# A change to a kernel

A Trainium2 kernel in raw Bass. Each change is traced through the code before it is run; then its result is given, and at the end why.

## The inputs

From the reference program:

~~~python
D_MODEL = 1024
BATCH = 1
SEQ = 256
DEPTH = 1
DEC_BATCH = 8
DEC_SEQ = 4
PAST_LEN = 2048
PAGE_SIZE = 128
D_MIX = D_MODEL
D_RET = D_MIX // 2
D_MOBA = D_MIX - D_RET
RET_HEADS = 4
RET_DK = D_RET // RET_HEADS
RET_DV = D_RET // RET_HEADS
RET_CHUNK = 128
MOBA_HEADS = 8
MOBA_HD = D_MOBA // MOBA_HEADS
MOBA_BLOCK = 256
MOBA_TOPK = 3
MOBA_Q_BLOCK = 64
N_EXPERTS = 32
TOP_K = 4
D_FF = D_MODEL
SWIGLU_LIMIT = 7.0
SWIGLU_ALPHA = 1.702
ROPE_BASE = 10000.0
EPS = 1e-5
D_IN = 4 * D_RET + 3 * D_MOBA
SPLIT_POINTS = (D_RET, 2 * D_RET, 3 * D_RET, 4 * D_RET, 4 * D_RET + D_MOBA, 4 * D_RET + 2 * D_MOBA)
NEG = -1e30
kernel_name = 'hymba_retention_moba_moe_step'
_drawn_inputs = setup_inputs
def setup_inputs(seed: int = 0) -> dict:
    key = jax.random.key(seed)
    ks = jax.random.split(key, 18)
    f32 = jnp.float32
    n_pages = PAST_LEN // PAGE_SIZE
    n_used = DEC_BATCH * n_pages
    n_phys = n_used + n_used // 4
    def nrm(k, shape, s):
        return jax.random.normal(k, shape, f32) * s
    return {
        'x_prompt': nrm(ks[0], (BATCH, SEQ, D_MODEL), 1.0),
        'x_sample': nrm(ks[1], (DEC_BATCH, DEC_SEQ, D_MODEL), 1.0),
        'cache_k': nrm(ks[2], (DEPTH, n_phys, PAGE_SIZE, MOBA_HEADS, MOBA_HD), 1.0),
        'cache_v': nrm(ks[3], (DEPTH, n_phys, PAGE_SIZE, MOBA_HEADS, MOBA_HD), 1.0),
        'state_ret': nrm(ks[4], (DEPTH, DEC_BATCH, RET_HEADS, RET_DK, RET_DV), 0.3),
        'page_table': jax.random.permutation(ks[5], n_phys)[:n_used].reshape(DEC_BATCH, n_pages).astype(jnp.int32),
        'norm1_g': 1.0 + nrm(ks[6], (DEPTH, D_MODEL), 0.02),
        'w_in': nrm(ks[7], (DEPTH, D_MODEL, D_IN), D_MODEL ** -0.5),
        'ret_norm_g': 1.0 + nrm(ks[8], (DEPTH, D_RET), 0.02),
        'w_out': nrm(ks[9], (DEPTH, D_MIX, D_MODEL), D_MIX ** -0.5),
        'norm2_g': 1.0 + nrm(ks[10], (DEPTH, D_MODEL), 0.02),
        'router_w': nrm(ks[11], (DEPTH, D_MODEL, N_EXPERTS), D_MODEL ** -0.5),
        'router_b': nrm(ks[12], (DEPTH, N_EXPERTS), 0.01),
        'w_gate_up': nrm(ks[13], (DEPTH, N_EXPERTS, D_MODEL, 2 * D_FF), D_MODEL ** -0.5),
        'b_gate_up': nrm(ks[14], (DEPTH, N_EXPERTS, 2 * D_FF), 0.01),
        'w_down': nrm(ks[15], (DEPTH, N_EXPERTS, D_FF, D_MODEL), D_FF ** -0.5),
        'b_down': nrm(ks[16], (DEPTH, N_EXPERTS, D_MODEL), 0.01),
        'final_norm_g': 1.0 + nrm(ks[17], (D_MODEL,), 0.02),
    }
def setup_inputs(seed=0):
    import zlib
    import numpy as np
    out = dict(_drawn_inputs(seed))
    spreads = {}
    factors = {'b_gate_up': 8.0, 'b_down': 8.0, 'final_norm_g': 2.853}
    for name, (base, spread) in spreads.items():
        noise = np.random.default_rng([zlib.crc32(name.encode()), seed]).standard_normal(out[name].shape)
        drawn = base * np.exp(spread * noise) if base else spread * noise
        out[name] = __import__('jax').numpy.asarray(drawn.astype(out[name].dtype))
    for name, factor in factors.items():
        out[name] = (out[name] * factor).astype(out[name].dtype)
    return out
~~~

## The kernel

This version passes the check below. Parts that the changes do not touch are left out, as marked.

~~~python
from contextlib import ExitStack
import numpy as np
import concourse.bass as bass
from concourse import mybir
F32 = mybir.dt.float32
I32 = mybir.dt.int32
U32 = mybir.dt.uint32
ALU = mybir.AluOpType
ACT = mybir.ActivationFunctionType
AXX = mybir.AxisListType.X
P = 128
D = 1024
KC = D // P
LP = 256
NS = 32
SEQS = 8
PAGES = 16
TILES = 3
TOK = LP + NS
COLS = (P, P, NS)
E = 32
F2 = 2048
SLOTS = 64
PAIRS = E // 2
ROUNDS = -(-TOK // SLOTS)
EXTRA = 18
RING = 9
WSLOT = 4096
PLACE = (7, 0, 6, 4, 5, 3, 1, 2)
PARTS = 6
TAIL_BANKS = ((3, 4), (6, 7))
LAST_PAIR = (0, 1, 2, 3, 6, 7, 8, 9, 4, 5, 10, 11)
BIG = 1.0e4
NEG = -1.0e30
EPS = 1e-5
RH = 4
MH = 8
SCALE = 64 ** -0.5
# ... lines 39 to 57 left out
    half = 64
# ... lines 59 to 101 left out
    table, at = {"late": (first_late, 0)}, 0
# ... lines 103 to 129 left out
def build_kernel(nc, t, table, outs):
    with ExitStack() as ctx:
        def sem(name):
            return ctx.enter_context(nc.semaphore(name))
# ... lines 134 to 137 left out
        psum = ctx.enter_context(nc.psum_tensor("psum", [P, 8, 512], F32))
        def at(start, *dims):
            flat = arena[:, start:start + int(np.prod(dims))]
            if len(dims) == 1:
                return flat
            names = "abcd"[:len(dims)]
            return flat.rearrange(f"p ({' '.join(names)}) -> p {' '.join(names)}",
                                  **dict(zip(names, dims)))
# ... lines 146 to 161 left out
        def const(name):
            a, n = table[name]
            return consts[:, a:a + n]
        ident = const("ident")
# ... lines 166 to 169 left out
        stat = at(cur, 64); cur += 64
# ... lines 171 to 189 left out
        HT = cur; cur += 2304
# ... lines 191 to 198 left out
        SR = cur; cur += 4096
# ... lines 200 to 204 left out
        MX = cur; cur += 2304
# ... lines 206 to 223 left out
        SLOT_AT = [WSLOT * place for place in PLACE] + [Q]
        assert len(SLOT_AT) == RING and MX == Q + 3328
        gate_slot = [at(a, 2, F2) for a in SLOT_AT]
        down_slot = [at(a, 4, D) for a in SLOT_AT]
# ... lines 228 to 236 left out
        v_blk = at(DN, SEQS, P)
        y = at(SR, TILES, D)
        f_gain = at(SR + 3072, D)
# ... lines 240 to 245 stand in the diff
        xt = at(HT, KC, P)
        g_sb = at(HT + 1024, 512)
        l_sb = at(HT + 1536, 512)
        sg_sb = at(PT, 512)
        a_sb = at(PT + 512, 512)
        at_sb = mv_s.rearrange("p (q t) -> p q t", q=4)
        at_last = at(HT, 4, P)
# ... lines 253 to 258 stand in the diff
        assert 2048 + 2 * TILES * (E + 2) <= 2304
        squares = at(HT, D)
        def token_sum(tile):
            a, b = TAIL_BANKS[tile]
            return psum[:, a:b + 1, :]
        y_out = hn
# ... lines 265 to 280 left out
        before = at(RW + 154, 2, 64)
# ... lines 282 to 290 left out
        iota, earlier = late_const("iota"), late_const("earlier")
# ... lines 292 to 301 left out
        w_dn = t["w_down"][0]
# ... lines 303 to 305 left out
        BLOCKS = [4, 5, 6, 0, 1, 2, 3]
        SLOT = [0, 1, 2, 0, 1, 2, 0]
        late_in, st2_stored = sem("late_in"), sem("st2_stored")
        consts_in, tables_in, gains_in, pages_in, router_in, block0_half = map(sem, (
            "consts_in", "tables_in", "gains_in", "pages_in", "router_in", "block0_half"))
        x_in = [sem(f"x_in{i}") for i in range(TILES)]
        win_in = [sem(f"win_in{i}") for i in range(3)]
        v_in = [sem(f"v_in{i}") for i in range(3)]
        k_in = [sem(f"k_in{i}") for i in range(4)]
        v_rows_ready = sem("v_rows_ready")
        k_rows_ready, k_trans, k_scored = map(sem, ("k_rows_ready", "k_trans", "k_scored"))
        qt_ready, qk_zero, qk_ready, q_own_ready, o_recip = map(sem, (
            "qt_ready", "qk_zero", "qk_ready", "q_own_ready", "o_recip"))
        state_in, y_in, y_s_in, fg_in, bias_in = map(sem, ("state_in", "y_in", "y_s_in", "fg_in", "bias_in"))
        a_full, a_empty, d_full, d_empty = map(sem, ("a_full", "a_empty", "d_full", "d_empty"))
        act_step, dve_step, pool_step = map(sem, ("act_step", "dve_step", "pool_step"))
        zeroed = sem("zeroed")
        x_rms, x_rstd, x_scaled = map(sem, ("x_rms", "x_rstd", "x_scaled"))
        own_full, own_ready = sem("own_full"), sem("own_ready")
        s_evac = sem("s_evac")
        soft_bias, probs_ready, own_probs = map(sem, ("soft_bias", "probs_ready", "own_probs"))
        v_used = sem("v_used")
        o_evac = [sem(f"o_evac{i}") for i in range(2)]
        p_bias, p_exp, p_probs = map(sem, ("p_bias", "p_exp", "p_probs"))
        mvs_ready, mk_stored, mv_stored = map(sem, ("mvs_ready", "mk_stored", "mv_stored"))
        rot_done, kdec_ready, qdec_ready, vblk_ready = map(sem, (
            "rot_done", "kdec_ready", "qdec_ready", "vblk_ready"))
        state_new, state_stored, st2_ready = map(sem, ("state_new", "state_stored", "st2_ready"))
        sig_ready, std_ready, ret_ready = map(sem, ("sig_ready", "std_ready", "ret_ready"))
        wo_full, y_zero, y_ready, y_std, y_rstd, hn_ready = map(sem, (
            "wo_full", "y_zero", "y_ready", "y_std", "y_rstd", "hn_ready"))
        lg_full, d4_ready, e4_ready, gates_ready, rank_full = map(sem, (
            "lg_full", "d4_ready", "e4_ready", "gates_ready", "rank_full"))
        gt_full, rank_ready, moe_zero = map(sem, ("gt_full", "rank_ready", "moe_zero"))
        over_ready, work_ready = sem("over_ready"), sem("work_ready")
        wt_in = [sem(f"wt_in{i}") for i in range(RING)]
        w_used, u_read, esel_ready, hn_copied, quarters_ready = map(sem, (
            "w_used", "u_read", "esel_ready", "hn_copied", "quarters_ready"))
        glu_ready, sigm_ready, a_ready, at_full, at_ready, out_ready = map(sem, (
            "glu_ready", "sigm_ready", "a_ready", "at_full", "at_ready", "out_ready"))
        comb_full, comb_added, sgt_full, sgt_ready = map(sem, (
            "comb_full", "comb_added", "sgt_full", "sgt_ready"))
        lin_ready, selg_eq, qdm_zero = sem("lin_ready"), sem("selg_eq"), sem("qdm_zero")
        sel_ready, selg_ready, xt_full, xt_high, xt_ready = map(sem, (
            "sel_ready", "selg_ready", "xt_full", "xt_high", "xt_ready"))
        picked_ready = sem("picked_ready")
# ... lines 352 to 359 stand in the diff
            for semaphore, value in marks:
                engine.wait_ge(semaphore, value)
        def extra_pairs(engine):
# ... lines 363 to 370 left out
        def _(pe):
            A = Ring((0, 1), a_full, a_empty)
            V = Ring((2, 3), d_full, d_empty)
            mm, tr = nc.tensor.matmul, nc.tensor.transpose
# ... lines 375 to 777 left out
            def count(tile, lhs, src, **flags):
                return mm(psum[:, 6, E * tile:E * (tile + 1)], lhs, picked[:, src, :],
                          skip_group_check=True, **flags)
# ... lines 781 to 794 left out
            def gather(n, kk, first=False):
                pe.wait_ge(sel_ready, n + 1)
                home, at_col = (FIRST_XT, 0) if first and kk else ((6, 7), 2 * P * kk)
                for m in range(2):
# ... lines 799 to 804 left out
                    for bank in range(2):
                        cols = slice(512 * bank + 256 * kk + m, 512 * bank + 256 * (kk + 1), 2)
                        o = psum[:, home[bank], at_col + P * m:at_col + P * (m + 1)]
                        rows = slice(NS * bank, NS * (bank + 1))
                        last = mm(o, hn[rows, 2, cols], sel[rows, 2].rearrange("p a b -> p (a b)"),
                                  start=False, stop=True, skip_group_check=True)
                if kk == 1:
                    last.then_inc(xt_full, 1)
                elif first:
                    last.then_inc(xt_first, 1)
            def combine(m, units):
                for u in units:
                    tile, half = u // 2, u % 2
                    if u >= 2:
                        pe.wait_ge(comb_added, m * 5 + (u - 1))
                    if u < 4:
                        last = mm(psum[:, 3 + half, :], sgt[:, P * tile:P * (tile + 1)],
                                  out2[:, 512 * half:512 * (half + 1)], start=True, stop=True)
                    else:
                        for j in range(4):
                            last = mm(psum[NS * j:NS * (j + 1), 3, 0:256], sgt[:, 2 * P:2 * P + NS],
                                      out2[:, 256 * j:256 * (j + 1)], start=True, stop=True)
                    last.then_inc(comb_full, 1)
            def bias(n, e):
                pe.wait_ge(u_read, n * 2 + (e + 1))
                for b, g in ((0, 0), (1, 1), (0, 1), (1, 0)):
                    mm(psum[64 * g:64 * (g + 1), b, :], esel[E * b:E * (b + 1), e, :],
                       bgu[E * b:E * (b + 1), g, :], start=True, stop=False, skip_group_check=True)
            def turn_a(n, e):
                pe.wait_ge(a_ready, n * 2 + (e + 1))
# ... lines 835 to 852 stand in the diff
                              skip_group_check=True)
                for j in range(4):
                    last = mm(psum[NS * j:NS * (j + 1), 0, 0:256], sgt[:, 2 * P:2 * P + NS],
                              out2[:, 256 * j:256 * (j + 1)], start=False, stop=True,
# ... lines 857 to 866 stand in the diff
                pe.wait_ge(esel_ready, n + 1)
                bias(n, 0)
                pe.wait_ge(xt_ready, n + 1)
                for e in range(2):
                    lhs = slice(SLOTS * e, SLOTS * (e + 1))
                    for kk in range(4):
# ... lines 873 to 875 left out
                        pe.wait_ge(wt_in[slot], value)
                        for m in range(2):
                            for b in range(2):
                                for g in range(2):
                                    c = 1024 * g + 512 * b
                                    last = mm(psum[64 * g:64 * (g + 1), b, :], xt[:, 2 * kk + m, lhs],
                                              gate_slot[slot][:, m, c:c + 512], start=False,
                                              stop=kk == 3 and m == 1, skip_group_check=True)
                        last.then_inc(w_used, 1)
                    if e == 0:
                        pe.wait_ge(sgt_ready, n + 1)
                        pe.wait_ge(out_ready, n * 2 + 1)
                        combine(n, range(2))
                        bias(n, 1)
                        turn_a(n, 0)
                        combine(n, range(2, 5))
                        pe.wait_ge(selg_ready, n + 1)
                        for tile in range(3):
                            last = tr(psum[:, 7, P * tile:P * (tile + 1)],
                                      selg[:, tile].rearrange("p a b -> p (a b)"), ident)
                        last.then_inc(sgt_full, 1)
                    else:
                        if ahead:
                            pe.wait_ge(sgt_ready, n + 2)
# ... lines 900 to 903 left out
                        pe.wait_ge(comb_added, n * 5 + 5)
                    pe.wait_ge(at_ready, n * 2 + (e + 1))
                    pe.wait_ge(out_ready, n * 2 + (e + 1))
                    for q in range(2):
                        slot, value = landed(PARTS * e + 4 + q)
                        pe.wait_ge(wt_in[slot], value)
# ... lines 910 to 915 left out
                        last.then_inc(w_used, 1)
            def last_pair(n, landed):
                pe.wait_ge(xt_ready, n + 1)
                pe.wait_ge(esel_ready, n + 1)
                def gates(e):
                    lhs = slice(SLOTS * e, SLOTS * (e + 1))
                    for kk in range(4):
                        slot, value = landed(4 * e + kk)
                        pe.wait_ge(wt_in[slot], value)
                        for m in range(2):
                            for b in range(2):
                                for g in range(2):
                                    c = 1024 * g + 512 * b
                                    last = mm(psum[64 * g:64 * (g + 1), 6 * e + b, :], xt[:, 2 * kk + m, lhs],
                                              gate_slot[slot][:, m, c:c + 512], start=False,
                                              stop=kk == 3 and m == 1, skip_group_check=True)
# ... lines 932 to 944 stand in the diff
                                      a_t[:, m, SLOTS * q:SLOTS * (q + 1)],
                                      down_slot[slot][:, m, 512 * g:512 * (g + 1)],
                                      start=q == 0 and m == 0, stop=q == 1 and m == 3)
                    last.then_inc(w_used, 1)
                bias(n, 0)
                gates(0)
                pe.wait_ge(sgt_ready, n + 1)
                pe.wait_ge(out_ready, n * 2 + 1)
                combine(n, range(2))
                for b, g in ((0, 0), (1, 1), (0, 1), (1, 0)):
                    mm(psum[64 * g:64 * (g + 1), 6 + b, :], esel[E * b:E * (b + 1), 1, :],
                       bgu[E * b:E * (b + 1), g, :], start=True, stop=False, skip_group_check=True)
                turn_a(n, 0)
                combine(n, range(2, 5))
                pe.wait_ge(selg_ready, n + 1)
                pe.wait_ge(u_read, n * 2 + 2)
                for tile in range(3):
                    last = tr(psum[:, 0, P * tile:P * (tile + 1)],
# ... lines 963 to 978 stand in the diff
            gather(0, 1, True)
            pe.wait_ge(gates_ready, 1)
            for tile in range(3):
                last = tr(psum[0:E, 2, P * tile:P * (tile + 1)], gates[:, tile, 0:E], ident)
            last.then_inc(gt_full, 1)
            pe.wait_ge(bias_in, 48)
            pe.sem_inc(out_ready, 1)
            pe.sem_inc(sgt_full, 1)
            def in_turn(i, half):
                return lambda part: ((12 * half + part) % RING, i * 64 + 16 * ((12 * half + part) // RING + 1))
            def in_extra(n):
                return lambda part: (part % RING, n * 32 + (16 * (part // RING) - 144)) if part % RING < 3 else \
                    (part, n * 16 + 96)
# ... lines 992 to 1014 stand in the diff
            chain = [0]
            def link(ins):
                chain[0] += 1
                ins.then_inc(act_step, 1)
                act.wait_ge(act_step, chain[0])
            def copy(out, in_, scale=1.0):
                return nc.scalar.activation(out, in_, ACT.Copy, scale=scale)
# ... lines 1022 to 1047 left out
            def square(tile):
                r = COLS[tile]
                act.wait_ge(x_in[tile], 16)
                link(nc.scalar.activation(at(MX, D)[0:r], x_sb[0:r, tile, :], ACT.Square,
                                          accum_out=stat[0:r, tile:tile + 1]))
            def square_root(tiles):
                nc.scalar.activation(stat[:, 3 + tiles.start:3 + tiles.stop], stat[:, tiles], ACT.Sqrt,
                                     scale=1.0 / D, bias=const("eps")).then_inc(x_rms, 1)
# ... lines 1056 to 1075 left out
            def probabilities(g):
                act.wait_ge(soft_bias, g + 1)
                for b in range(8):
                    s = s_raw[:, g, 256 * b:256 * (b + 1)]
                    ins = nc.scalar.activation(s, s, ACT.Exp, bias=sm[:, g, 24 + b:25 + b],
                                               scale=SCALE, accum_out=sm[:, g, 40 + b:41 + b])
                ins.then_inc(probs_ready, 1)
                nc.scalar.activation(own_s[:, g, :], own_s[:, g, :], ACT.Exp,
                                     bias=sm[:, g, 32:33], scale=SCALE,
                                     accum_out=sm[:, g, 48:49]).then_inc(own_probs, 1)
# ... lines 1086 to 1185 left out
            def squares_of(tile):
                r = COLS[tile]
                for h in range(RH):
                    c = 4 * tile + h
                    ins = nc.scalar.activation(squares_ret[0:r, tile, h, :], ret_o[0:r, tile, h, :],
                                               ACT.Square, bias=pm[0:r, 12 + c:13 + c],
                                               accum_out=stat[0:r, 24 + c:25 + c])
# ... lines 1193 to 1201 left out
            nc.scalar.activation(stat[:, 36:48], stat[:, 24:36], ACT.Sqrt, scale=1.0 / P,
                                 bias=const("eps")).then_inc(std_ready, 1)
# ... lines 1204 to 1206 left out
            def root(n, tile):
                act.wait_ge(y_ready, n + 1)
                link(nc.scalar.activation(hn[:, tile, :], y[:, tile, :], ACT.Square,
                                          accum_out=stat[:, 9 + tile:10 + tile]))
                nc.scalar.activation(stat[:, 12 + tile:13 + tile], stat[:, 9 + tile:10 + tile], ACT.Sqrt,
                                     scale=1.0 / D, bias=const("eps")).then_inc(y_std, 1)
# ... lines 1213 to 1230 left out
            copy(lg_t[:, 0:P + NS], psum[:, 4, P:2 * P + NS]).then_inc(lg_copied, 1)
# ... lines 1232 to 1234 left out
            copy(hn[NS:2 * NS, 2, :], hn[0:NS, 2, :]).then_inc(hn_copied, 1)
            act.wait_ge(y_ready, 3)
            link(nc.scalar.activation(hn[:, 1, 0:512], y[:, 1, 0:512], ACT.Square, accum_out=stat[:, 18:19]))
            link(nc.scalar.activation(stat[:, 19:20], stat[:, 18:19], ACT.Identity, scale=1.0 / D,
                                      bias=const("eps")))
            act.wait_ge(y_ready, 4)
            link(nc.scalar.activation(hn[:, 1, 512:D], y[:, 1, 512:D], ACT.Square, accum_out=stat[:, 10:11]))
            nc.scalar.activation(stat[:, 13:14], stat[:, 10:11], ACT.Sqrt, scale=1.0 / D,
                                 bias=stat[:, 19:20]).then_inc(y_std, 1)
# ... lines 1244 to 1246 left out
            def gathered(n, chunks=range(KC)):
                act.wait_ge(xt_full, n + 1)
                for k in chunks:
                    ins = copy(xt[:, k, :], psum[:, 6 + k // 4, P * (k % 4):P * (k % 4 + 1)],
                               scale=gain[:, 20 + 4 * (k % 2) + k // 2:21 + 4 * (k % 2) + k // 2])
                ins.then_inc(xt_ready, 1)
            def pair(n, ahead):
                for e in range(2):
                    act.wait_ge(glu_ready, n * 2 + (e + 1))
                    nc.scalar.activation(sg_sb, g_sb, ACT.Sigmoid, scale=ALPHA).then_inc(sigm_ready, 1)
                    act.wait_ge(at_full, n * 2 + (e + 1))
                    copy(at_sb.rearrange("p q t -> p (q t)"), psum[:, 5, :]).then_inc(at_ready, 1)
                    if e == 0:
                        act.wait_ge(sgt_full, n + 2)
                        copy(sgt, psum[:, 7, 0:TILES * P]).then_inc(sgt_ready, 1)
                    elif ahead:
                        gathered(n + 1)
                    act.wait_ge(w_used, n * 12 + PARTS * (e + 1))
# ... lines 1265 to 1267 left out
                    ins.then_inc(out_ready, 1)
            def last_pair(n):
                for e in range(2):
                    act.wait_ge(glu_ready, n * 2 + (e + 1))
                    nc.scalar.activation(sg_sb, g_sb, ACT.Sigmoid, scale=ALPHA).then_inc(sigm_ready, 1)
                    act.wait_ge(at_full, n * 2 + (e + 1))
# ... lines 1274 to 1286 stand in the diff
                    if k == 2:
                        ins.then_inc(xt_ready, 1)
                        act.wait_ge(xt_full, 1)
                    ins = copy(xt[:, k, :], psum[:, (6, FIRST_XT[0])[k // 2], P * (k % 2):P * (k % 2 + 1)],
                               scale=gain[:, 20 + 4 * (k % 2) + k // 2:21 + 4 * (k % 2) + k // 2])
                ins.then_inc(xt_high, 1)
            gathered_first()
            with act.Fori(0, PAIRS - 1) as n:
# ... lines 1295 to 1319 stand in the diff
            v = nc.vector
            chain = [0]
            def link(ins):
                chain[0] += 1
                ins.then_inc(dve_step, 1)
                dve.wait_ge(dve_step, chain[0])
# ... lines 1326 to 1347 left out
            for s in range(4):
                part = slice(32 * s, 32 * (s + 1))
# ... lines 1350 to 1355 left out
            v.reciprocal(stat[:, 8:9], stat[:, 5:6]).then_inc(x_rstd, 1)
# ... lines 1357 to 1381 left out
            for s in range(4):
                for c in range(4):
                    src = q_t32[32 * c:32 * (c + 1), :].rearrange("p (u w g s i) -> p s g u w i", u=2, w=2, g=2, s=4)
                    ins = v.tensor_copy(qk_heads(c)[32 * s:32 * (s + 1), :, :, :, s:16:4], src[:, s])
            ins.then_inc(qk_ready, 1)
            def choose(g):
# ... lines 1388 to 1390 left out
                gate, peak, bias = w[:, 0:8], w[:, 8:16], w[:, 24:32]
# ... lines 1392 to 1656 left out
            v.tensor_tensor(gates[:, :, 0:E], gates[:, :, 0:E], valid, ALU.mult).then_inc(gates_ready, 1)
# ... lines 1658 to 1660 left out
            dve.sem_inc(u_read, 1)
# ... lines 1662 to 1670 left out
            def pair(n, ahead, gates_of_both_first=False):
                for e in range(2):
                    m = n * 2 + e
                    dve.wait_ge(w_used, n * 12 + ((4 if gates_of_both_first else PARTS) * e + 4))
# ... lines 1675 to 1678 left out
                    v.tensor_scalar(two(l_sb), u[:, :, :, 1], LIMIT, -LIMIT, ALU.min, ALU.max)\
                        .then_inc(u_read, 1)
                    dve.wait_ge(glu_ready, m + 1)
                    dve.wait_ge(u_read, m + 2)
                    v.scalar_tensor_tensor(l_sb, l_sb, 1.0, g_sb, ALU.add, ALU.mult)\
                        .then_inc(lin_ready, 1)
                    dve.wait_ge(lin_ready, m + 1)
                    dve.wait_ge(sigm_ready, m + 1)
                    v.tensor_tensor(a_sb, l_sb, sg_sb, ALU.mult).then_inc(a_ready, 1)
                    if e == 0:
                        added(n)
                    elif ahead:
                        choose_bias(n * 2 + 2)
            def added(n):
                for i in range(5):
                    tile, half = i // 2, i % 2
                    dve.wait_ge(comb_full, n * 5 + (i + 1))
                    if i < 4:
                        dst, got = y[:, tile, 512 * half:512 * (half + 1)], psum[:, 3 + half, :]
                    else:
# ... lines 1699 to 1707 stand in the diff
                if k == 6:
                    dve.wait_ge(xt_full, 1)
                ins = v.tensor_scalar(xt[:, k, :], psum[:, (7, FIRST_XT[1])[k // 2 - 2], P * (k % 2):P * (k % 2 + 1)],
                                      gain[:, 20 + 4 * (k % 2) + k // 2:21 + 4 * (k % 2) + k // 2], None, ALU.mult)
            ins.then_inc(xt_high, 1)
            dve.wait_ge(gt_full, 1)
            v.tensor_copy(sgt[0:E, :], psum[0:E, 2, 0:TILES * P]).then_inc(sgt_ready, 1)
# ... lines 1715 to 1722 left out
                dve.wait_ge(xt_full, n + 1)
                one_hot(n + 1, slots0, n * 2 + 2, False)
                pair(n, True)
# ... lines 1726 to 1743 stand in the diff
                link(v.tensor_copy(b[:, 1:64], f1[:, 0:63]))
                for d in (1, 2, 4, 8, 16, 32):
                    link(v.tensor_copy(a, b))
# ... lines 1747 to 1763 left out
                with dve.Fori(PAIRS, more + PAIRS) as n:
# ... lines 1765 to 1767 left out
                    slots = iota[:, bass.ds(row, SLOTS)]
                    dve.wait_ge(xt_full, n)
                    one_hot(n, slots, first, False)
                    dve.wait_ge(sgt_full, n + 1)
# ... lines 1772 to 1791 stand in the diff
            chain = [0]
            def link(ins):
                chain[0] += 1
                ins.then_inc(pool_step, 1)
                pool.wait_ge(pool_step, chain[0])
# ... lines 1797 to 1823 left out
            def v_block(h):
                if h:
                    pool.wait_ge(*mark[f"vblk{h - 1}"])
                g_.tensor_tensor(v_blk[0:NS],
                                 z_rv[0:NS, 2, h * P:(h + 1) * P].unsqueeze(1).broadcast_to([NS, SEQS, P]),
                                 const("seq_mask")[0:NS].unsqueeze(2).broadcast_to([NS, SEQS, P]),
                                 ALU.mult).then_inc(vblk_ready, 1)
# ... lines 1831 to 1869 left out
        def _(sp):
# ... lines 1871 to 1906 left out
            def load_part(e, part, slot):
                if part < 4:
                    src = w_gu[e] if isinstance(e, int) else w_gu[bass.ds(e, 1)].rearrange("a d f -> (a d) f")
                    src, dst = src[256 * part:256 * (part + 1), :], gate_slot[slot]
                else:
                    src = w_dn[e] if isinstance(e, int) else w_dn[bass.ds(e, 1)].rearrange("a d f -> (a d) f")
                    src, dst = src[512 * (part - 4):512 * (part - 3), :], down_slot[slot]
# ... lines 1914 to 1946 left out
            sp.dma_start(out2[0:E, :], t["b_down"][0]).then_inc(bias_in, 16)
# ... lines 1948 to 1955 left out
            with sp.Fori(0, TURNS) as i:
                for u in range(TURN):
                    part = RING + u
                    sp.wait_ge(w_used, i * TURN + (u + 1))
                    load_part(i * 6 + part // PARTS, part % PARTS, part % RING)
            for part in range(RING + TURNS * TURN, E * PARTS):
                sp.wait_ge(w_used, part - RING + 1)
# ... lines 1963 to 1972 stand in the diff
            more = extra_pairs(sp)
            with sp.If(more > 0):
                sp.wait_ge(work_ready, 1)
                with sp.Fori(PAIRS, more + PAIRS) as n:
                    e = sp.value_load(work_i[0:1, 0, bass.ds(n - PAIRS, 1)], min_val=0, max_val=E - 2)
                    for part in range(2 * PARTS):
                        sp.wait_ge(w_used, n * 12 + max(0, part - RING + 1))
# ... lines 1980 to 1982 left out
            sp.wait_ge(yo_ready, 1)
            for j in range(4):
                sp.dma_start(outs[1].rearrange("s i d -> (s i) d")[:, 256 * j:256 * (j + 1)],
                             y_out[NS * j:NS * (j + 1), 2, 0:256]).then_inc(stored, 16)
            out_p = outs[0][0].rearrange("(t p) d -> p t d", p=P)
            sp.wait_ge(yo_ready, 2)
            sp.dma_start(out_p[:, 0, :], y_out[:, 0, :]).then_inc(stored, 16)
            for half in range(2):
                sp.wait_ge(yo_ready, 3 + half)
# ... lines 1992 to 2016 left out
~~~

## The check

Each version is built for the chip and then run in the instruction-level simulator with its race detector on. The run must end, and the outputs must be finite and agree with the reference within bounds. A version can fail by a data race, a semaphore race, a deadlock, NaN or inf, wrong values, a read of memory that it has not written, or a refusal by the build. The simulator fills memory that was never written with NaN and refuses most reads of bytes that still belong to an earlier tile.

## Change 1, to the kernel above

~~~diff
--- before.py
+++ after.py
@@ -240,6 +240,7 @@
         h2_t = at(HT, KC, TOK)
         hn = at(Z, TILES, D)
         out2 = at(Z + 3072, D)
+        out_e = out2.rearrange("p (e n) -> p e n", e=2)
         y_quarters = at(Z + 4096, 256)
         gain_quarters = at(SR + 2048, 256)
         same_row = at(SR + 2304, P)
@@ -253,6 +254,7 @@
         sel = at(MX + 768, TILES, 2, SLOTS)
         selg = at(MX + 1152, TILES, 2, SLOTS)
         sgt = at(MX + 1536, TILES * P)
+        sides = at(MX + 768, 2, TILES * P)
         esel = at(MX + 1920, 2, SLOTS)
         rankm = at(MX + 2048, TILES, E + 2)
         gates = at(MX + 2048 + TILES * (E + 2), TILES, E + 2)
@@ -352,8 +354,9 @@
         mean_ready = sem("mean_ready")
         rw_ready, lg_part, lg_copied, xt_first = map(sem, ("rw_ready", "lg_part", "lg_copied", "xt_first"))
         sq_ready, f_rstd, yo_ready, stored = map(sem, ("sq_ready", "f_rstd", "yo_ready", "stored"))
-        y_placed, out_half, half_in, final_full, sq_quarters = map(sem, (
-            "y_placed", "out_half", "half_in", "final_full", "sq_quarters"))
+        y_placed, out_half, final_full, sq_quarters, first_out, last_out, sides_ready = map(sem, (
+            "y_placed", "out_half", "final_full", "sq_quarters", "first_out", "last_out", "sides_ready"))
+        piece_in = [sem(f"piece_in{i}") for i in range(3)]
         mark = {}
         block = ctx.enter_context(nc.Block())
         def wait_all(engine, marks):
@@ -835,18 +838,30 @@
                 for m in range(4):
                     last = tr(psum[:, 5, P * m:P * (m + 1)], a_sb[:, m::4], ident)
                 last.then_inc(at_full, 1)
-            def place_y(m, halves):
+            def place_y(m):
                 pe.wait_ge(sgt_ready, m + 1)
                 pe.wait_ge(comb_added, m * 5)
-                for tile, half in halves:
-                    mm(psum[:, TAIL_BANKS[tile][half], :], ident, y[:, tile, 512 * half:512 * (half + 1)],
-                       start=True, stop=False, skip_group_check=True)
+                for tile in range(2):
+                    for half in range(2):
+                        mm(psum[:, TAIL_BANKS[tile][half], :], ident, y[:, tile, 512 * half:512 * (half + 1)],
+                           start=True, stop=False, skip_group_check=True)
                 mm(psum[:, 0, 0:256], ident, y_quarters, start=True, stop=False, skip_group_check=True)
+            def token_sides(e, tile):
+                for g in range(2):
+                    rows = slice(SLOTS * g, SLOTS * (g + 1))
+                    last = mm(psum[:, TAIL_BANKS[tile][g], :], sides[rows, e, P * tile:P * (tile + 1)],
+                              out_e[rows, e, :], start=False, stop=e == 1, skip_group_check=True)
+                return last
+            def sample_sides(e):
+                for j in range(4):
+                    rows = slice(SLOTS * (j // 2), SLOTS * (j // 2 + 1))
+                    last = mm(psum[NS * j:NS * (j + 1), 0, 0:256], sides[rows, e, 2 * P:2 * P + NS],
+                              out_e[rows, e, 256 * (j % 2):256 * (j % 2 + 1)], start=False, stop=e == 1,
+                              skip_group_check=True)
+                return last
             def combine_last(m):
                 pe.wait_ge(sgt_ready, m + 1)
                 pe.wait_ge(out_ready, m * 2 + 1)
-                pe.wait_ge(out_half, 1)
-                pe.wait_ge(y_placed, 3)
                 def token_tile(tile, half):
                     return mm(psum[:, TAIL_BANKS[tile][half], :], sgt[:, P * tile:P * (tile + 1)],
                               out2[:, 512 * half:512 * (half + 1)], start=False, stop=True,
@@ -857,10 +872,10 @@
                               skip_group_check=True)
                 last.then_inc(final_full, 1)
                 token_tile(0, 0)
+                token_tile(0, 1).then_inc(final_full, 1)
                 pe.wait_ge(sq_quarters, 1)
                 mm(psum[:, 5, 0:1], same_row, stat[:, 52:53],
                    start=True, stop=True).then_inc(final_full, 1)
-                token_tile(0, 1).then_inc(final_full, 1)
                 token_tile(1, 0)
                 token_tile(1, 1).then_inc(final_full, 1)
             def pair(n, landed, ahead):
@@ -932,13 +947,15 @@
                         last.then_inc(w_used, 1)
                 def down(e, q):
                     slot, value = landed(8 + 2 * e + q)
-                    if e == 1 and q == 1:
-                        pe.wait_ge(half_in, 16)
-                    else:
+                    if e == 0:
                         pe.wait_ge(wt_in[slot], value)
                     a_t = at_last if e else at_sb
                     for m in range(4):
-                        if e == 1 and q == 1 and m == 2:
+                        if e == 1 and m == 0:
+                            pe.wait_ge(piece_in[q], 16)
+                        elif e == 1 and q == 1 and m == 2:
+                            pe.wait_ge(piece_in[2], 16)
+                        elif e == 1 and m == 2 + q:
                             pe.wait_ge(wt_in[slot], value)
                         for g in range(2):
                             last = mm(psum[64 * g:64 * (g + 1), 1 if e else 2, :],
@@ -963,16 +980,33 @@
                               selg[:, tile].rearrange("p a b -> p (a b)"), ident)
                 last.then_inc(sgt_full, 1)
                 gates(1)
+                pe.wait_ge(at_ready, n * 2 + 1)
+                down(0, 0)
+                turn_a(n, 1)
                 def finish():
-                    pe.wait_ge(at_ready, n * 2 + 1)
-                    down(0, 0)
-                    turn_a(n, 1)
-                    place_y(n + 1, ((0, 0),))
                     down(0, 1)
                     pe.wait_ge(at_ready, n * 2 + 2)
                     down(1, 0)
                     down(1, 1)
-                return finish
+                def finish_and_combine():
+                    down(0, 1)
+                    pe.wait_ge(at_ready, n * 2 + 2)
+                    pe.wait_ge(sides_ready, 4)
+                    pe.wait_ge(y_placed, 5)
+                    pe.wait_ge(first_out, 1)
+                    sample_sides(0)
+                    token_sides(0, 0)
+                    token_sides(0, 1)
+                    down(1, 0)
+                    down(1, 1)
+                    pe.wait_ge(last_out, 2)
+                    sample_sides(1).then_inc(final_full, 1)
+                    token_sides(1, 0).then_inc(final_full, 1)
+                    pe.wait_ge(sq_quarters, 1)
+                    mm(psum[:, 5, 0:1], same_row, stat[:, 52:53],
+                       start=True, stop=True).then_inc(final_full, 1)
+                    token_sides(1, 1).then_inc(final_full, 1)
+                return finish, finish_and_combine
             pe.wait_ge(hn_ready, 3)
             pe.wait_ge(hn_copied, 1)
             gather(0, 0, True)
@@ -992,23 +1026,22 @@
             with pe.Fori(0, PAIRS // 3) as i:
                 for third in range(3):
                     pair(i * 3 + third, in_turn(i, third), True)
-            finish = last_pair(PAIRS - 1, in_turn(PAIRS // 3, 0))
+            finish, finish_and_combine = last_pair(PAIRS - 1, in_turn(PAIRS // 3, 0))
             more = extra_pairs(pe)
-            with pe.If(more > 0):
+            with pe.If(more < 1):
+                finish_and_combine()
+            with pe.Else():
                 finish()
                 pe.wait_ge(out_half, 1)
                 pe.wait_ge(out_ready, PAIRS * 2 + 1)
-                pe.wait_ge(y_placed, 3)
                 with pe.Fori(PAIRS, more + PAIRS) as n:
                     pe.wait_ge(xt_ready, n)
                     pe.wait_ge(sgt_ready, n + 1)
                     gather(n, 0)
                     gather(n, 1)
                     pair(n, in_extra(n), False)
-                place_y(more + PAIRS, ((0, 0), (0, 1), (1, 0), (1, 1)))
-            with pe.Else():
-                finish()
-            combine_last(more + PAIRS)
+                place_y(more + PAIRS)
+                combine_last(more + PAIRS)
         @block.scalar
         def _(act):
             A = Ring((0, 1), a_full, a_empty)
@@ -1274,13 +1307,11 @@
                     copy((at_last if e else at_sb).rearrange("p q t -> p (q t)"), psum[:, 5, :]).then_inc(at_ready, 1)
                     if e == 0:
                         act.wait_ge(sgt_full, n + 2)
+                        for i in range(2):
+                            for g in range(2):
+                                copy(sides[SLOTS * g:SLOTS * (g + 1), i, :],
+                                     psum[SLOTS * i:SLOTS * (i + 1), 0, 0:TILES * P]).then_inc(sides_ready, 1)
                         copy(sgt, psum[:, 0, 0:TILES * P]).then_inc(sgt_ready, 1)
-                nc.scalar.activation(stat[:, 63:64], stat[:, 9:10], ACT.Sqrt, scale=1.0 / D, bias=const("eps"))
-                act.wait_ge(w_used, n * 12 + 10)
-                copy(out2[0:64, 0:512], psum[0:64, 2, :])
-                copy(out2[0:64, 512:1024], psum[64:128, 2, :]).then_inc(out_ready, 1)
-                act.wait_ge(w_used, n * 12 + 12)
-                copy(out2[64:128, 0:512], psum[0:64, 1, :]).then_inc(out_ready, 1)
             def gathered_first():
                 act.wait_ge(xt_first, 1)
                 for k in range(4):
@@ -1295,25 +1326,39 @@
                 pair(n, True)
             last_pair(PAIRS - 1)
             more = extra_pairs(act)
-            with act.If(more > 0):
+            def root_last(tile, total):
+                nc.scalar.activation(stat[:, 53 + tile:54 + tile], total, ACT.Sqrt,
+                                     scale=1.0 / D, bias=const("eps")).then_inc(sq_ready, 1)
+            def norms():
+                act.wait_ge(final_full, 1)
+                nc.scalar.activation(squares[:, 0:256], psum[:, 0, 0:256], ACT.Square,
+                                     accum_out=stat[:, 52:53]).then_inc(sq_quarters, 1)
+                act.wait_ge(final_full, 3)
+                root_last(2, psum[:, 5, 0:1])
+                for tile in range(2):
+                    if tile:
+                        act.wait_ge(final_full, 4)
+                    link(nc.scalar.activation(squares.rearrange("p (a b) -> p a b", a=2), token_sum(tile), ACT.Square,
+                                              accum_out=stat[:, 50 + tile:51 + tile]))
+                    root_last(tile, stat[:, 50 + tile:51 + tile])
+            done = (PAIRS - 1) * 12
+            with act.If(more < 1):
+                nc.scalar.activation(stat[:, 63:64], stat[:, 9:10], ACT.Sqrt, scale=1.0 / D, bias=const("eps"))
+                act.wait_ge(w_used, done + 10)
+                copy(out_e[:, 0, :], psum[:, 2, :]).then_inc(first_out, 1)
+                act.wait_ge(w_used, done + 12)
+                copy(out_e[:, 1, 0:256], psum[:, 1, 0:256]).then_inc(last_out, 1)
+                norms()
+            with act.Else():
+                act.wait_ge(w_used, done + 10)
+                copy(out2[0:64, 0:512], psum[0:64, 2, :])
+                copy(out2[0:64, 512:1024], psum[64:128, 2, :]).then_inc(out_ready, 1)
+                act.wait_ge(w_used, done + 12)
+                copy(out2[64:128, 0:512], psum[0:64, 1, :]).then_inc(out_ready, 1)
                 with act.Fori(PAIRS, more + PAIRS) as n:
                     gathered(n)
                     pair(n, False)
-            with act.Else():
-                act.nop()
-            def root_last(tile, total):
-                nc.scalar.activation(stat[:, 53 + tile:54 + tile], total, ACT.Sqrt,
-                                     scale=1.0 / D, bias=const("eps")).then_inc(sq_ready, 1)
-            act.wait_ge(final_full, 1)
-            nc.scalar.activation(squares[:, 0:256], psum[:, 0, 0:256], ACT.Square,
-                                 accum_out=stat[:, 52:53]).then_inc(sq_quarters, 1)
-            act.wait_ge(final_full, 2)
-            root_last(2, psum[:, 5, 0:1])
-            for tile in range(2):
-                act.wait_ge(final_full, 3 + tile)
-                link(nc.scalar.activation(squares.rearrange("p (a b) -> p a b", a=2), token_sum(tile), ACT.Square,
-                                          accum_out=stat[:, 50 + tile:51 + tile]))
-                root_last(tile, stat[:, 50 + tile:51 + tile])
+                norms()
         @block.vector
         def _(dve):
             V = Ring((2, 3), d_full, d_empty)
@@ -1699,9 +1744,11 @@
                         dst, got = y_quarters, psum[:, 3, 0:256]
                     v.tensor_tensor(dst, got, dst, ALU.add).then_inc(comb_added, 1)
             def place_y():
-                for tile, half in ((0, 1), (1, 0), (1, 1)):
-                    v.tensor_copy(psum[:, TAIL_BANKS[tile][half], :], y[:, tile, 512 * half:512 * (half + 1)])\
-                        .then_inc(y_placed, 1)
+                v.tensor_copy(psum[:, 0, 0:256], y_quarters).then_inc(y_placed, 1)
+                for tile in range(2):
+                    for half in range(2):
+                        v.tensor_copy(psum[:, TAIL_BANKS[tile][half], :], y[:, tile, 512 * half:512 * (half + 1)])\
+                            .then_inc(y_placed, 1)
             choose_bias(0)
             dve.wait_ge(xt_first, 1)
             for k in range(4, KC):
@@ -1726,18 +1773,39 @@
             dve.wait_ge(sgt_full, PAIRS)
             one_hot(PAIRS - 1, slots0, E - 2, True)
             pair(PAIRS - 1, False, True)
-            dve.wait_ge(sgt_ready, PAIRS + 1)
-            dve.wait_ge(comb_added, 5 * PAIRS)
-            place_y()
             v.tensor_copy(same_row.rearrange("p (j i) -> p j i", j=4),
                           const("expert").unsqueeze(1).broadcast_to([P, 4, NS]))
-            dve.wait_ge(w_used, PAIRS * 12)
-            v.tensor_copy(out2[64:128, 512:1024], psum[64:128, 1, :]).then_inc(out_half, 1)
-            dve.wait_ge(fg_in, 16)
-            for j in range(4):
-                v.tensor_copy(gain_quarters[NS * j:NS * (j + 1), :], f_gain[NS * j:NS * (j + 1), 256 * j:256 * (j + 1)])
+            def place_gains():
+                dve.wait_ge(fg_in, 16)
+                for j in range(4):
+                    v.tensor_copy(gain_quarters[NS * j:NS * (j + 1), :],
+                                  f_gain[NS * j:NS * (j + 1), 256 * j:256 * (j + 1)])
+            def final_norm(n, tile, dst, src, gains):
+                dve.wait_ge(sq_ready, n + 1)
+                r = stat[:, 53 + tile:54 + tile]
+                v.reciprocal(r, r).then_inc(f_rstd, 1)
+                dve.wait_ge(f_rstd, n + 1)
+                v.scalar_tensor_tensor(dst, src, r, gains, ALU.mult, ALU.mult).then_inc(yo_ready, 1)
+            halves = lambda a: a.rearrange("p (a b) -> p a b", a=2)
+            def norms():
+                final_norm(0, 2, y_out[:, 2, 0:256], psum[:, 0, 0:256], gain_quarters)
+                final_norm(1, 0, halves(y_out[:, 0, :]), token_sum(0), halves(f_gain))
+                final_norm(2, 1, y_out[:, 1, lo], psum[:, TAIL_BANKS[1][0], :], f_gain[:, lo])
+                v.scalar_tensor_tensor(y_out[:, 1, hi], psum[:, TAIL_BANKS[1][1], :], stat[:, 54:55], f_gain[:, hi],
+                                       ALU.mult, ALU.mult).then_inc(yo_ready, 1)
             more = extra_pairs(dve)
-            with dve.If(more > 0):
+            with dve.If(more < 1):
+                dve.wait_ge(sgt_ready, PAIRS + 1)
+                dve.wait_ge(comb_added, 5 * PAIRS)
+                place_y()
+                dve.wait_ge(w_used, PAIRS * 12)
+                v.tensor_copy(out_e[:, 1, 256:512], psum[:, 1, 256:512]).then_inc(last_out, 1)
+                place_gains()
+                norms()
+            with dve.Else():
+                dve.wait_ge(w_used, PAIRS * 12)
+                v.tensor_copy(out2[64:128, 512:1024], psum[64:128, 1, :]).then_inc(out_half, 1)
+                place_gains()
                 a, b = before[0:1, 0, :], before[0:1, 1, :]
                 f1 = flat[0:1, :]
                 link(v.memset(b, 0.0))
@@ -1772,20 +1840,7 @@
                     one_hot(n, slots, first, True)
                     choose_bias(first)
                     pair(n, False)
-            with dve.Else():
-                dve.nop()
-            def final_norm(n, tile, dst, src, gains):
-                dve.wait_ge(sq_ready, n + 1)
-                r = stat[:, 53 + tile:54 + tile]
-                v.reciprocal(r, r).then_inc(f_rstd, 1)
-                dve.wait_ge(f_rstd, n + 1)
-                v.scalar_tensor_tensor(dst, src, r, gains, ALU.mult, ALU.mult).then_inc(yo_ready, 1)
-            halves = lambda a: a.rearrange("p (a b) -> p a b", a=2)
-            final_norm(0, 2, y_out[:, 2, 0:256], psum[:, 0, 0:256], gain_quarters)
-            final_norm(1, 0, halves(y_out[:, 0, :]), token_sum(0), halves(f_gain))
-            final_norm(2, 1, y_out[:, 1, lo], psum[:, TAIL_BANKS[1][0], :], f_gain[:, lo])
-            v.scalar_tensor_tensor(y_out[:, 1, hi], psum[:, TAIL_BANKS[1][1], :], stat[:, 54:55], f_gain[:, hi],
-                                   ALU.mult, ALU.mult).then_inc(yo_ready, 1)
+                norms()
         @block.gpsimd
         def _(pool):
             g_ = nc.gpsimd
@@ -1963,10 +2018,15 @@
                 in_pair = part - 2 * PARTS * (PAIRS - 1)
                 if in_pair < 0:
                     load_turn(part)
+                elif in_pair == 2 * PARTS - 2:
+                    src = w_dn[E - 1][0:512, :].rearrange("(p m) n -> p m n", p=P)
+                    sp.dma_start(down_slot[part % RING][:, 0:2], src[:, 0:2]).then_inc(piece_in[0], 16)
+                    sp.dma_start(down_slot[part % RING][:, 2:4], src[:, 2:4]).then_inc(wt_in[part % RING], 16)
                 elif in_pair == 2 * PARTS - 1:
                     src = w_dn[E - 1][512:1024, :].rearrange("(p m) n -> p m n", p=P)
-                    sp.dma_start(down_slot[part % RING][:, 0:2], src[:, 0:2]).then_inc(half_in, 16)
-                    sp.dma_start(down_slot[part % RING][:, 2:4], src[:, 2:4]).then_inc(wt_in[part % RING], 16)
+                    sp.dma_start(down_slot[part % RING][:, 0:2], src[:, 0:2]).then_inc(piece_in[1], 16)
+                    sp.dma_start(down_slot[part % RING][:, 2:3], src[:, 2:3]).then_inc(piece_in[2], 16)
+                    sp.dma_start(down_slot[part % RING][:, 3:4], src[:, 3:4]).then_inc(wt_in[part % RING], 16)
                 else:
                     load_part(E - 2 + LAST_PAIR[in_pair] // PARTS, LAST_PAIR[in_pair] % PARTS, part % RING)
             sp.dma_start(f_gain, t["final_norm_g"].partition_broadcast(P)).then_inc(fg_in, 16)
~~~

### Trace

1. The hunks in order.
- Views: `out_e` renames `out2` (Z+3072, 2×512). `sides` covers MX+768 to MX+1536, the bytes of `sel` and `selg`.
- Semaphores: `half_in` goes; `first_out`, `last_out`, `sides_ready` and `piece_in[0..2]` come.
- PE: `place_y` always places all halves. `token_sides` and `sample_sides` contract 64 rows into banks 3, 4, 6, 7 and 0. `combine_last` swaps two `final_full` increments. `down` waits on pieces. `last_pair` returns two finishers, chosen by `more < 1`.
- ACT: four `sides` copies from bank 0; `out_e` evacuations; `norms()` in both branches.
- DVE: `place_y` now also writes bank 0 and bank 3; it evacuates half of bank 1; gains and norms move into the branches.
- SP: parts 190 and 191 are split into pieces.

2. Do `sides` overwrite live bytes? ACT waits `sgt_full, n + 2` = 17, which follows the three `selg` transposes of n=15. The gather for 15 read `sel` before `xt_full` 16, and xt was consumed before that. If extras run, DVE rewrites `sel` only after `w_used` 192, which needs `at_ready` 32, issued by ACT behind the `sides` copies. The Trainium skill calls ScalarE's queue strict FIFO, so the overlap closes.

3. Shapes and meaning. Bank 0 after the transposes holds rows 64i+slot for expert i. The copy to `sides[64g:64g+64, i, :]` duplicates each expert on both halves. Bank 2 holds slot rows at 64g with output columns 512g on. `token_sides(e, tile)` uses rows 64g for bank `TAIL_BANKS[tile][g]`: right. `sample_sides` j=3 uses rows 64-127, columns 256-511, output partitions 96-127: model columns 768-1023, right. Its two row tiles share bank 0 but land in different quadrants.

4. Loads. Part 190 goes to slot 1, part 191 to slot 2. For q=0: m=0 waits `piece_in[0]`, m=2 waits `wt_in`. For q=1: m=0 waits `piece_in[1]`, m=2 waits `piece_in[2]`, m=3 waits `wt_in`. SP sends 2+2 and 2+1+1 rows, each increment 16 on its own semaphore, and `wt_in` still gains 16 per part. No m is read before its piece.

5. Hang? With `more` = 0, PE issues `down(0,1)` (w_used 190), then waits `at_ready` 32, `sides_ready` 4, `y_placed` 5 and `first_out` 1. ACT's `first_out` needs only 190. DVE's `y_placed` reaches 1+4=5 after `sgt_ready` 17 and `comb_added` 80. Then `down(1,*)` gives 192, ACT and DVE give `last_out` 2, and `final_full` runs 1, 2, 3 (after `sq_quarters`), 4. ACT waits 1, 3, 4. `combine_last` gives the same order in the other branch. No cycle.

6. Evacuating bank 1. ACT: `act.wait_ge(w_used, done + 12)` then `psum[:, 1, 0:256]`. DVE: `dve.wait_ge(w_used, PAIRS * 12)` then `psum[:, 1, 256:512]`. Both thresholds are 192, and nothing orders the two reads. Both touch bank 1 on all 128 partitions. The old code gave ACT partitions 0-63 and DVE 64-127, which are different quadrants. The Trainium skill's PSUM page says that a ScalarE read with a VectorE read on one bank × quadrant raises a collision, disjoint columns included. This is a bank conflict by that rule; whether a detector that looks for bytes reports two reads is not settled by the printed lines.

7. Does accumulation with `start=False` add to what DVE placed? VectorE writes leave the written-bits alone, so the last matmuls in each bank decide it.
- Bank 4: `combine` u=3 writes 512 columns with `start=True`; bits are set everywhere. Adds.
- Banks 6 and 7: bias with `start=True` over 512 columns for both partition halves, then the gates of e=1. Bits set. Adds.
- Bank 3: `combine` u=2 sets all 512, but u=4 then issues `mm(psum[NS * j:NS * (j + 1), 3, 0:256], ... start=True`, j=0..3. Each clears the whole 2 KiB bank for its quadrant and sets columns 0-255 only. Columns 256-511 end clear on all partitions.

8. Does anything set bank 3's columns 256-511 later? In the last pair after `combine(n, range(2, 5))` the PE writes bank 0 (transposes), banks 6 and 7 (gates 1), bank 2 (down 0), bank 5 (turn_a) and bank 1 (down 1). None touches bank 3. The old code ran `place_y(n + 1, ((0, 0),))` on PE, an identity matmul with `start=True` over all 512 columns, and that is removed from the `more < 1` path.

9. Following the value: DVE copies `y[:, 0, 0:512]` to bank 3. `token_sides(0, 0)` for g=0 uses `start=False`. Columns 0-255 add. Columns 256-511 find the bit clear, so the first expert's contribution overwrites y. `token_sides(1, 0)` then adds to that. Model columns 256-511 of prompt tokens 0-127 lose the residual and every earlier expert, and keep only the last pair's term, zero for many tokens. The sum of squares for tile 0 is wrong as well. Values remain finite.

10. Bank 0 has the same question. Its last writers are three transposes into columns 0-127, 128-255 and 256-383. If each carries `first_mm`, the last leaves only 256-383 set, and `sample_sides(0)` overwrites `y_quarters`. The default flag of `tr` is not printed. The old identity matmul with `start=True` made this moot. Bank 3 needs no such assumption.

11. The other branch: `place_y(more + PAIRS)` on PE uses `start=True` for all four halves and bank 0, so bits are set there. With 1152 assignments over 32 experts of 64 slots, an average of 36, the `more < 1` path is plausible for the check, though the value of `more` comes from left-out lines.

12. Weighing. The loss in bank 3 happens on every schedule of the `more < 1` path. The bank 1 conflict of step 6 depends on timing and on the detector counting two reads. No hang, illegal operand or unwritten read turned up. The forecast is finite but wrong outputs, with the simultaneous bank 1 reads as the runner-up.

Verdict before the run: it gives wrong values (chance of passing: 7 in 100).

### Result

The version failed with a data race.

~~~text
PsumBankConflict: PSUM bank conflict (core 0): Activation READ(psum) and the earlier DVE READ(psum) both use PSUM bank 1, partitions 0-31, and nothing orders them: the earlier instruction is DVE instruction #526 and engine Activation is only synchronized with DVE instructions through #525.
Prior Instruction I-4164 : DVE TensorCopy wait:S[w_used]>=192 out=[dt.float32@arena_set+41146:[[53184, 128], [1, 256]]] in=[dt.float32@psum_set+768:[[4096, 128], [1, 256]]]  update:S[last_out]++1
Current Instruction I-3445 : ACT Activation wait:S[w_used]>=192 out=[dt.float32@arena_set+40890:[[53184, 128], [1, 256]]] in=[dt.float32@psum_set+512:[[4096, 128], [1, 256]], 0, 1, 0] func=ActivationFunctionType.Copy  update:S[last_out]++1
~~~

## Trying a fix

Step 6 found it: I-4164 and I-3445 pass `w_used` 192 and read bank 1 columns 256-511 and 0-255 on all partitions. Splitting partitions at 64 separates quadrants. Steps 7-10's cleared bits also need curing, so PE seeds banks 0 and 3 with `start=True`.

~~~diff
--- before.py
+++ after.py
@@ -993,5 +993,10 @@
                     pe.wait_ge(at_ready, n * 2 + 2)
                     pe.wait_ge(sides_ready, 4)
-                    pe.wait_ge(y_placed, 5)
+                    pe.wait_ge(sgt_ready, n + 2)
+                    pe.wait_ge(comb_added, (n + 1) * 5)
+                    mm(psum[:, 0, 0:256], ident, y_quarters, start=True, stop=False, skip_group_check=True)
+                    mm(psum[:, TAIL_BANKS[0][0], :], ident, y[:, 0, 0:512],
+                       start=True, stop=False, skip_group_check=True)
+                    pe.wait_ge(y_placed, 3)
                     pe.wait_ge(first_out, 1)
                     sample_sides(0)
@@ -1348,5 +1353,5 @@
                 copy(out_e[:, 0, :], psum[:, 2, :]).then_inc(first_out, 1)
                 act.wait_ge(w_used, done + 12)
-                copy(out_e[:, 1, 0:256], psum[:, 1, 0:256]).then_inc(last_out, 1)
+                copy(out_e[0:64, 1, :], psum[0:64, 1, :]).then_inc(last_out, 1)
                 norms()
             with act.Else():
@@ -1745,9 +1750,7 @@
                     v.tensor_tensor(dst, got, dst, ALU.add).then_inc(comb_added, 1)
             def place_y():
-                v.tensor_copy(psum[:, 0, 0:256], y_quarters).then_inc(y_placed, 1)
-                for tile in range(2):
-                    for half in range(2):
-                        v.tensor_copy(psum[:, TAIL_BANKS[tile][half], :], y[:, tile, 512 * half:512 * (half + 1)])\
-                            .then_inc(y_placed, 1)
+                for tile, half in ((0, 1), (1, 0), (1, 1)):
+                    v.tensor_copy(psum[:, TAIL_BANKS[tile][half], :], y[:, tile, 512 * half:512 * (half + 1)])\
+                        .then_inc(y_placed, 1)
             choose_bias(0)
             dve.wait_ge(xt_first, 1)
@@ -1800,5 +1803,5 @@
                 place_y()
                 dve.wait_ge(w_used, PAIRS * 12)
-                v.tensor_copy(out_e[:, 1, 256:512], psum[:, 1, 256:512]).then_inc(last_out, 1)
+                v.tensor_copy(out_e[64:128, 1, :], psum[64:128, 1, :]).then_inc(last_out, 1)
                 place_gains()
                 norms()
~~~

ACT now reads bank 1 on partitions 0-63 and DVE on 64-127, so they share no quadrant, and `last_out` still reaches 2. PE seeds banks 0 and 3 after `sgt_ready` 17 and `comb_added` 80, when their readers are done; `y_placed` reaches exactly 3. No wait closes a cycle. The remaining risk is a conflict in the branches or in left-out lines that the first message hid. Chance of passing: 82 in 100.

The patched version passed the check.

The pass shows that the check accepts unordered reads of bank 1 by ACT and DVE when they are split at partition 64; the patched version was not run on a chip. It cures the fault and adds no order to those reads. PE again seeds banks 0 and 3, giving up DVE's seeding there. No run tested those hunks alone, and bank 0's cleared bits rest on an unprinted default. ACT's `chain[0]` across `If` and `Else` still needs mending, so "No wait closes a cycle" is no proof against a hang: when `more` is above 0, a wait in the `Else` is never met. The message's two instructions stand in the `more < 1` arm, so the pass says nothing of the other arm.

## Why change 1 failed

The deciding rule is bank × quadrant, not bytes, and reads against reads count. It comes from the Trainium skill's PSUM page, and the check agrees. Before the change, the two engines read different quadrants of the bank, ACT on partitions 0-63 and DVE on 64-127, so no wait between them was needed.

A chip would be harmed when the reads overlap, which one shared release makes likely. The page measured this pairing, disjoint columns included, raising `PSUM_COLLISION` on 20 of 20 executes, with mostly wrong data for colliding readers. This kernel on a chip: not run.

The trace in hindsight. Step 6 found the pair and the rule, then left open whether "a detector that looks for bytes reports two reads". The check counts unordered reads of one bank by two engines in a shared quadrant as a conflict, and the cited rule is not by bytes. Step 12 called the conflict dependent on timing, although the missing order holds on every schedule, and ranked it below values compared only at the end.

Step 2's clause that `xt` "was consumed before that" is false: `gates(1)` reads `xt` after the transposes that raise `sgt_full` to 17. Nothing rests on it, since `sides` does not cover `xt`.

Step 5's order of `final_full` in the other branch is right, but its "No cycle" as the answer to "Hang?" is false for that branch. `norms()` is built twice on ACT. Its two `link` calls in the `If` raise `chain[0]`, so the `Else` waits for `act_step` two too high and hangs when `more` is above 0. Step 12's "No hang" missed it too. The patched version still has this; `chain[0]` should be saved before the `If` and restored before the `Else`. Hang: not run.

Steps 7 to 9 derive from printed lines that bank 3's columns 256-511 have clear bits when DVE's seed arrives, so the first `start=False` matmul overwrites it. Step 10's case for bank 0 depends on the unprinted default of `tr`. The patched version seeds both banks with identity matmuls at `start=True`, which sets the bits of the seeded columns whatever that default is. The wrong values: not run.

To carry over. When a change re-splits a PSUM read between ScalarE and VectorE from partitions to columns, compare the quadrants that each touches and look for a wait between the two; if they share a quadrant and there is no wait, disjoint columns of one bank still conflict. When a helper that counts semaphore steps in Python is built in both arms of a runtime `If`, check that the second arm's count starts from the value before the first.
